# A change to a kernel

A Trainium2 kernel in raw Bass. Each change is traced through the code before it is run; then its result is given, and at the end why.

## The inputs

From the reference program:

~~~python
D_MODEL = 1024
BATCH = 1
SEQ = 256
DEPTH = 4
N_MIXERS = 3
N_CONV_LAYERS = (DEPTH + 2) // 3
N_LRU_LAYERS = (DEPTH + 1) // 3
N_MLA_LAYERS = DEPTH // 3
CONV_WIDTH = 3
LRU_WIDTH = 1280
LRU_BLOCKS = 10
LRU_BLOCK_W = LRU_WIDTH // LRU_BLOCKS
LRU_CONV_WIDTH = 4
LRU_C = 8.0
MLA_HEADS = 8
Q_LORA_RANK = 384
KV_LORA_RANK = 256
QK_NOPE_DIM = 128
QK_ROPE_DIM = 64
V_HEAD_DIM = 128
ROPE_THETA = 10000.0
Q_BLOCK = 128
D_FF = ((8 * D_MODEL // 3 + 255) // 256) * 256
NORM_EPS = 1e-6
DEPTH_2 = 2
GRID_W = 64
CTX_LEN = 256
N_MIXERS_2 = 2
N_ATT_LAYERS = (DEPTH_2 + 1) // 2
N_MLSTM_LAYERS = DEPTH_2 // 2
ATT_HEADS = 8
ATT_KV_HEADS = 2
ATT_GROUP = ATT_HEADS // ATT_KV_HEADS
ATT_HEAD_DIM = D_MODEL // ATT_HEADS
ROPE_PAIRS_PER_AXIS = ATT_HEAD_DIM // 4
MLSTM_HEADS = 4
MLSTM_V_DIM = D_MODEL // MLSTM_HEADS
MLSTM_QK_DIM = MLSTM_V_DIM // 2
MLSTM_CONV_W = 3
MLSTM_CHUNK = 64
D_FF_2 = 2816
N_MOD = 9
DEEPNORM_ALPHA = (2.0 * DEPTH_2) ** 0.25
LN_EPS = 1e-5
RMS_EPS = 1e-6
def setup_inputs(seed=0):
    out = dict(first_inputs(seed))
    for name, value in second_inputs(seed + 1).items():
        if name != "x":
            out[name + "_2"] = value
    return out
def setup_inputs(seed=0):
    import zlib
    import numpy as np
    out = dict(_drawn_inputs(seed))
    spreads = {}
    factors = {'lru_conv_b': 8.0,
     'lru_gate_a_b': 8.0,
     'lru_gate_x_b': 8.0,
     'mla_q_norm': 8.0,
     'mla_kv_norm': 8.0,
     'mla_qn_norm': 8.0,
     'mla_qr_norm': 8.0,
     'mla_kn_norm': 8.0,
     'mla_kr_norm': 8.0,
     'ctx_2': 5.026,
     'ada_b_2': 6.459,
     'att_q_gain_2': 25.854,
     'att_k_gain_2': 26.404,
     'ml_conv_w_2': 2.725,
     'ml_conv_b_2': 64.0,
     'ml_norm_g_2': 47.738}
    for name, (base, spread) in spreads.items():
        noise = np.random.default_rng([zlib.crc32(name.encode()), seed]).standard_normal(out[name].shape)
        drawn = base * np.exp(spread * noise) if base else spread * noise
        out[name] = __import__('jax').numpy.asarray(drawn.astype(out[name].dtype))
    for name, factor in factors.items():
        out[name] = (out[name] * factor).astype(out[name].dtype)
    return out
~~~

## The kernel

This version passes the check below. Parts that the changes do not touch are left out, as marked.

~~~python
from contextlib import ExitStack
import math
import numpy as np
import concourse.bass as bass
from concourse import mybir
P = 128
D = 1024
T = 256
T2 = 2 * T
KD = D // P
FF = 2816
KF = FF // P
# ... lines 13 to 15 left out
HEADS, ROPE, NOPE = 8, 64, 128
Q_RANK, KV_RANK = 384, 256
N_MOD = 9
# ... lines 19 to 23 left out
AHEAD = 3
FIRST_SPLITS = (2, 4, 6)
BANKS = 4
MOD_WIDTH = 512
MOD_GROUPS = DEPTH_2 * N_MOD * D // MOD_WIDTH
MOD_BODIES = MOD_GROUPS // DEPTH
MOD_SLOTS = 4
MOD_AFTER = {0: (0, 1), 1: (2,), 2: (3,), 3: ()}
# ... lines 32 to 58 left out
N_ML_CONST = 3 * P
class Product:
    def __init__(self, name, outs, ktiles, width, weights, row=0, cuts=None, per_chunk=1, cols=None,
                 readers=None, mods=None):
        self.name, self.outs, self.ktiles, self.width = name, outs, ktiles, width
        self.weights, self.row = weights, row
# ... lines 65 to 68 left out
        self.mods = mods
# ... lines 70 to 127 left out
class Tally:
    def __init__(self, engine, sem):
        self.engine, self.sem, self.n, self.i, self.per = engine, sem, 0, None, 0
    def at(self, n):
        return n if self.i is None else n + self.i * self.per
    def did(self, ins, by=1):
        ins.then_inc(self.sem, by)
        self.n += by
        return self.n
    def expect(self, by=1):
        self.n += by
        self.engine.wait_ge(self.sem, self.at(self.n))
        return self.n
    def need(self, n):
        if n > 0:
            self.engine.wait_ge(self.sem, self.at(n))
    def skip(self, n=1):
        self.n += n
    def link(self, ins):
        self.need(self.did(ins))
# ... lines 148 to 152 left out
def build_blocks(nc, dram, out):
    stages = plan()
    first_out, first_chunk, o, c = [], [], 0, 0
# ... lines 156 to 195 left out
    with ctx:
        def sem(name):
            return ctx.enter_context(nc.semaphore(name))
        place = [nc.sbuf_base + (-nc.sbuf_base) % 32]
        def sb(name, shape, dt=F32, at=None):
            where = place if at is None else at
            t = nc.alloc_sbuf_tensor_at(name, shape, dt, offset=where[0])
            size = 4
            for x in shape[1:]:
                size *= x
            where[0] += size + (-size) % 32
            assert where[0] <= nc.sbuf_usable_end, (name, where[0], nc.sbuf_usable_end)
            return t
# ... lines 209 to 217 left out
        mod_rows = silu[0:4, :, T:T2]
# ... lines 219 to 230 left out
        at = [region]
# ... lines 232 to 234 left out
        at = [region]
# ... lines 236 to 240 left out
        at = [region]
# ... lines 242 to 251 left out
        at = [region]
# ... lines 253 to 270 left out
        at = [region]
# ... lines 272 to 278 left out
        at = after_mla
# ... lines 280 to 284 left out
        at = [region]
        ml_const = sb("ml_const", [P, N_ML_CONST], F32, at)
        ml_pad = sb("ml_pad", [P, 2, T + 2], F32, at)
        ml_cv = sb("ml_cv", [P, 2, 2, T], F32, at)
        ml_q = sb("ml_q", [P, 4, T], F32, at)
        ml_k = sb("ml_k", [P, 4, T2], F32, at)
        ml_vt = sb("ml_vt", [P, 4, D], F32, at)
        ml_og = sb("ml_og", [P, KD, T], F32, at)
# ... lines 293 to 305 stand in the diff
        lo_split = sem("lo_split")
        part_used = sem("part_used")
        out_ready = sem("out_ready")
        read_dve = sem("read_dve")
# ... lines 310 to 316 left out
        mod_landed = [sem(f"mod_landed_{i}") for i in range(MOD_SLOTS)]
        mod_hi_split = sem("mod_hi_split")
        mod_lo_split = sem("mod_lo_split")
        mod_used = sem("mod_used")
        mod_rows_copied = sem("mod_rows_copied")
# ... lines 322 to 329 left out
        pe_ready = sem("pe_ready")
# ... lines 331 to 334 left out
        probs_ready = sem("probs_ready")
        probs_scaled = sem("probs_scaled")
        transposed = sem("transposed")
        turned = sem("turned")
# ... lines 339 to 344 stand in the diff
        stored = sem("stored")
        def const(name, n=None, rows=P):
            a = CONST_AT[name]
            return cst[0:rows, a:a + (n or CONST_SIZES[name])]
        def param(name, i=0, rows=P):
            a = PARAM_AT[name] + i
            return par[0:rows, a:a + 1]
        ones = const("ones")
# ... lines 353 to 356 left out
        def mla_norms():
            sel = [ma_const[0:32, P * n:P * n + P] for n in range(5)]
            one = [const("ident", rows=32)[:, r:r + 1].to_broadcast([32, P]) for r in range(16)]
            return ([(ma_q[:, h, :], h, False, param("qn_norm"), one[h]) for h in range(8)]
                    + [(ma_k[:, h, :], 8 + h, False, param("kn_norm"), one[8 + h]) for h in range(8)]
                    + [(ma_q[:, 8 + n, :], 16 + 2 * n, True, param("qr_norm"), sel[n]) for n in range(4)]
                    + [(ma_k[:, 8, :], 24, True, param("kr_norm"), sel[4])])
        def gqa_norms():
            one = [const("ident", rows=32)[:, r:r + 1].to_broadcast([32, P]) for r in range(16)]
# ... lines 366 to 369 left out
        def mla_units():
            units = []
            for h in range(HEADS):
                half = slice(64 * (h % 2), 64 * (h % 2) + 64)
                for i in range(2):
                    rows, keys = slice(i * P, i * P + P), (i + 1) * P
# ... lines 376 to 379 left out
        def gqa_units():
            units = []
            for h in range(HEADS):
                for i in range(4):
                    keys = slice(0, T2) if i < 2 else slice(T, T2)
                    units.append(([(ga_q[:, h, i * P:i * P + P], ga_k[:, h // 4, keys])],
# ... lines 386 to 396 left out
                groups.append(([(ga_vt[:, 2 + kt, v], kt, 0) for kt in range(2)],
                               x_hi[:, h, T:T2], x_lo[:, h, T:T2]))
            return groups
        def lat_keys(direction):
# ... lines 401 to 409 stand in the diff
            def small(dst, src):
                sp.dma_start(dst, src).then_inc(inputs_landed, 16)
            def load(k, j, i, iterations, per):
                s = stages[k]
                c = first_chunk[k] + j
# ... lines 415 to 419 left out
                if s.per_chunk > 1:
                    row, a = s.row + j, 0
                    step = per
                else:
                    row, a = s.row + tiles[0][0], tiles[0][1] * P
                    step = 4
                n = len(tiles) * P
                src = dram[s.weights][row if i is None else row + i * step, :, a:a + n]
                sp.dma_start(raw[:, c % SLOTS, 0:n], src).then_inc(landed[c % SLOTS], 16)
# ... lines 429 to 431 left out
            for k, s in enumerate(stages):
                start, count, per = bodies(k)
# ... lines 434 to 448 left out
        def _(pool):
# ... lines 450 to 453 left out
            pool.dma_start(ma_pos[:], dram["positions"].to_broadcast([P, T])).then_inc(consts_landed, 16)
# ... lines 455 to 457 left out
            pool.dma_start(ml_const[:], dram["ml_consts"]).then_inc(consts_landed, 16)
        @block.tensor
        def _(pe):
# ... lines 461 to 511 left out
            def modulation(g, o, i):
                for j in MOD_AFTER[o]:
                    n = MOD_SLOTS * g + j + 1
                    pe.wait_ge(mod_lo_split, n if i is None else n + i * MOD_SLOTS)
# ... lines 516 to 521 left out
                    m.then_inc(mod_used, 1)
                if o == 3:
                    pe.wait_ge(mod_rows_copied, g + 1 if i is None else g + 1 + i)
# ... lines 525 to 587 left out
            def attention(units, groups):
                u0, g0 = cnt["u"], cnt["g"]
                def scores(u):
                    parts, keys, _ = units[u]
                    if u >= 2:
                        pe.wait_ge(probs_ready, u0 + u - 1)
                    for n, (q, kx) in enumerate(parts):
                        m = pe.matmul(ps[:, 4 + u % 2, 0:keys], q, kx, start=(n == 0), stop=(n == len(parts) - 1))
                    m.then_inc(scores_ready, 1)
                def turn(u):
                    keys = units[u][1]
# ... lines 599 to 605 left out
                def values(g):
                    pe.wait_ge(turned, u0 + 2 * g + 2)
                    if g >= 2:
                        pe.wait_ge(operand_ready, opnd.n + g - 1)
                    parts = groups[g][0]
                    for n, (v, kt, a) in enumerate(parts):
                        m = pe.matmul(ps[:, g % 2, a:T], v, so_pt[:, g % 2, kt, a:T], start=(n == 0),
                                      stop=(n == len(parts) - 1), skip_group_check=True)
                    m.then_inc(pv_done, 1)
                scores(0)
                for u in range(len(units)):
                    if u + 1 < len(units):
                        scores(u + 1)
                    if u % 2 == 0 and u >= 2:
                        values(u // 2 - 1)
                    turn(u)
                values(len(groups) - 1)
                cnt["u"] += len(units)
                cnt["g"] += len(groups)
            def mlstm():
                from_dve.expect()
                for t in range(4):
# ... lines 628 to 657 stand in the diff
                for h in range(4):
                    from_act.expect()
                    for v in range(2):
                        m = pe.matmul(ps[:, 4 + h, 0:T], ones, ml_sq(h, v), start=(v == 0),
                                      stop=(v == 1))
                    mine.did(m)
            pe.wait_ge(inputs_landed, 48)
            for k, s in enumerate(stages):
                if s.mods == 0:
                    from_dve.expect()
                opnd.n = operands_before[k] + FRESH[s.name]
                if s.name == "mla_uq":
# ... lines 670 to 696 left out
        def _(dve):
            step = Tally(dve, dve_step)
# ... lines 699 to 703 left out
            to_pe, from_pe = Tally(dve, dve_ready), Tally(dve, pe_ready)
            to_act, from_act = Tally(dve, for_act), Tally(dve, for_dve)
            head_sq, head_sq_used = Tally(dve, head_squares), Tally(dve, head_squares_used)
            region_done = Tally(dve, region_free)
            tallies = dict(step=step, opnd=opnd, silus=silus)
            link = step.link
            cnt = dict(u=0, g=0)
            split_to = [0]
            tt, ts, stt = dve.tensor_tensor, dve.tensor_scalar, dve.scalar_tensor_tensor
            def split(c, i=None, iterations=1, per=0):
                k, j = owner[c]
                n = len(stages[k].tiles_of(j)) * P
                slot = c % SLOTS
                dve.wait_ge(hi_split, linear(lambda x: x + 1, c, per, i, iterations))
                tt(w_lo[:, slot, 0:n], raw[:, slot, 0:n], w_hi[:, slot, 0:n].bitcast(F32),
                   ALU.subtract).then_inc(lo_split, 1)
            def split_ahead(k, o):
                last = min(first_chunk[k] + stages[k].chunk_of(o)[-1] + AHEAD, n_chunks - 1)
                while split_to[0] <= last:
# ... lines 723 to 732 stand in the diff
                       ALU.subtract).then_inc(mod_lo_split, 1)
            def arrived(k, o, i=None, iterations=1):
                g = first_out[k] + o
                dve.wait_ge(out_ready, linear(lambda x: x + 1, g, 4, i, iterations))
                s = stages[k]
# ... lines 738 to 742 left out
            def next_operand(o, gain, first=False):
                from_act.expect()
                opnd.did(stt(x_lo[:, o, 0:T], res[:, o, 0:T], gain, x_hi[:, o, 0:T].bitcast(F32),
                             ALU.mult, ALU.subtract))
                from_act.expect()
                if o == 0:
                    ins = dve.tensor_copy(acc[:, 0:T], silu[:, 0, 0:T])
                else:
                    ins = tt(acc[:, 0:T], acc[:, 0:T], silu[:, o % 2, 0:T], ALU.add)
# ... lines 752 to 774 left out
            def read_out(k, o, layer, i=None, iterations=1):
# ... lines 776 to 849 left out
                elif name == "att_in":
                    dst = ga_q[:, o, :] if o < 8 else ga_k[:, o - 8, :] if o < 10 else ga_v[:, o - 10, :]
                    done_with(dve.tensor_copy(dst, bank))
                elif name == "ml_in":
                    if o == 0:
                        link(ts(ml_row[:, 0, :], bank[0:64, :], param("ml_bias_i", rows=64), None, ALU.add))
                        done_with(dve.tensor_copy(ml_row[:, 1, :], bank[64:P, :]))
                        link(ts(ml_row[:, 1, :], ml_row[:, 1, :], param("ml_bias_f", rows=64), None, ALU.add))
                    elif o < 9:
                        taps = [param("ml_conv_w", (o - 1) * 3 + j) for j in range(3)]
                        if o >= 3:
                            from_act.expect()
                        if o < 5:
                            done_with(dve.tensor_copy(ml_pad[:, 0, 1:T + 1], bank))
                            conv(ml_cv[:, o % 2, 0, :], lambda j: ml_pad[:, 0, j:j + T], taps, T,
                                 bias=param("ml_conv_b", o - 1), last=to_act.did)
                        else:
                            done_with(dve.tensor_copy(ml_pad[:, :, 1:T + 1], bank.rearrange("p (a t) -> p a t", a=2)))
                            conv(ml_cv[:, o % 2, :, :], lambda j: ml_pad[:, :, j:j + T], taps, T2,
# ... lines 869 to 874 stand in the diff
                s = stages[k]
                bank = arrived(k, o)
                w = s.width
                hs = halves(w)
                for a, b, v in hs:
                    gate = mod[:, layer, (2 + 3 * pos) * KD + o, v:v + 1]
                    ins = ts(prod[:, a:b], bank[:, a:b], gate, None, ALU.mult)
                    if b == w:
                        bank_read(k, o, ins)
                    else:
                        step.did(ins)
                link(stt(res[:, o, 0:w], res[:, o, 0:w], ALPHA, prod[:, 0:w], ALU.mult, ALU.add))
                if o == 0:
                    link(dve.tensor_copy(acc[:, 0:w], res[:, o, 0:w]))
                else:
                    ins = tt(acc[:, 0:w], acc[:, 0:w], res[:, o, 0:w], ALU.add)
# ... lines 891 to 893 left out
            def modulated(o, layer, pos, width):
                if o >= 2:
                    opnd.need(opnd.n - 1)
                for a, b, v in halves(width):
                    shift = mod[:, layer, 3 * pos * KD + o, v:v + 1]
                    scale = mod[:, layer, (3 * pos + 1) * KD + o, v:v + 1]
# ... lines 900 to 922 left out
            def log_sigmoid(x, t, n):
                link(stt(t[0], x, -1.0, x, ALU.mult, ALU.max))
                to_act.did(ts(t[0], t[0], -1.0, None, ALU.mult))
                from_act.expect()
                to_act.did(ts(t[2], t[1], 1.0, None, ALU.add))
                from_act.expect()
                link(stt(t[1], t[2], -1.0, t[1], ALU.add, ALU.subtract))
                link(dve.reciprocal(t[2], t[2]))
                link(tt(t[1], t[1], t[2], ALU.mult))
                link(tt(t[0], t[0], t[1], ALU.subtract))
                link(stt(x, x, 0.0, t[0], ALU.min, ALU.subtract))
# ... lines 934 to 969 left out
            def attention(units, groups, scale, masked):
                u0, g0 = cnt["u"], cnt["g"]
                def maximum(u):
                    keys, mask = units[u][1], units[u][2]
                    m = so_m[:, u % 2, :]
                    dve.wait_ge(scores_ready, u0 + u + 1)
                    src = ps[:, 4 + u % 2, 0:keys]
                    if u >= 2:
                        dve.wait_ge(probs_ready, u0 + u - 1)
                    if masked:
                        link(stt(so_s[:, u % 2, 0:keys], src, scale, mask, ALU.mult, ALU.add))
                        dve.tensor_reduce(m[:, 0:1], so_s[:, u % 2, 0:keys], AX.X, ALU.max,
                                          negate=True).then_inc(max_ready, 1)
                    else:
                        link(dve.tensor_reduce(m[:, 1:2], src, AX.X, ALU.max, negate=True))
                        ts(m[:, 0:1], m[:, 1:2], scale, None, ALU.mult).then_inc(max_ready, 1)
                def normalise(u):
                    keys = units[u][1]
                    dve.wait_ge(probs_ready, u0 + u + 1)
                    link(dve.reciprocal(so_m[:, u % 2, 3:4], so_m[:, u % 2, 2:3]))
                    p = so_p[:, u % 2, 0:keys]
                    ts(p, p, so_m[:, u % 2, 3:4], None, ALU.mult).then_inc(probs_scaled, 1)
# ... lines 992 to 997 left out
                        maximum(u + 1)
                    if u % 2 == 1 and u >= 3:
                        result(u // 2 - 1)
                    normalise(u)
# ... lines 1002 to 1014 stand in the diff
                        first = initial
                        for a in (T, 0):
                            d, s_, one = dst[rows, a:a + T], src[rows, a:a + T], r[3][rows, a:a + T]
                            if rev:
                                d, s_, one = d[:, ::-1], s_[:, ::-1], one[:, ::-1]
                            link(dve.tensor_tensor_scan(d, one, s_, first, ALU.mult, op))
                            end = a if rev else a + T - 1
                            first = dst[rows, end:end + 1]
                scan(r[4], r[1], 0.0, ALU.add)
                to_pe.did(tt(r[2], r[0], r[4], ALU.subtract))
# ... lines 1025 to 1069 stand in the diff
                    for v in range(2):
                        x = ml_h[:, 2 * h + v, :]
                        ins = tt(x, x, ml_den[:, 0, :], ALU.subtract)
                        (to_act.did if v else step.did)(ins)
                    to_act.need(to_act.n)
                from_pe.skip(4)
                for h in range(4):
                    from_act.expect()
                    link(dve.reciprocal(ml_q[:, h, :], ml_q[:, h, :]))
                    for v in range(2):
                        n = 2 * h + v
                        x = ml_h[:, n, :]
                        link(tt(x, x, ml_q[:, h, :], ALU.mult))
                        link(stt(x, x, param("ml_norm_g", n), ml_og[:, n, :], ALU.mult, ALU.mult))
                        to_operand(x_hi[:, n, 0:T], x_lo[:, n, 0:T], x)
            def run(k, layer, pos):
                s = stages[k]
                count = sum(bodies(k, AHEAD)[:2]) if s.name in ("ffn_in", "ffn_in_2") else 0
                if s.mods is not None:
                    count = MOD_BODIES
                def one(o, i=None, iterations=1):
                    if s.readers[o] == "act":
                        return
                    if s.name in ("ffn_out_2", "att_out", "ml_out"):
                        delta(k, o, layer, pos)
                    else:
                        read_out(k, o, layer, i, iterations)
                o = 0
                if count:
                    split_ahead(k, 0)
                    assert split_to[0] == first_chunk[k] + AHEAD + 1
                    one(0)
                    split_ahead(k, 1)
                    one(1)
                    split_modulation(s, 1)
                    split_ahead(k, 2)
                    one(2)
                    split_modulation(s, 2)
                    split_ahead(k, 3)
                    one(3)
                    split_modulation(s, 3)
                    counts = dict(step=4, opnd=2, silus=2) if s.name == "ffn_in" else dict(step=2, opnd=2, silus=0)
                    with dve.Fori(0, count - 1) as i:
# ... lines 1113 to 1120 stand in the diff
                    split_to[0] += 4 * (count - 1)
                    o = 4 * count
                for o in range(o, s.outs):
                    split_ahead(k, o)
                    one(o)
                    split_modulation(s, o)
            def modulation(m):
                dve.wait_ge(mod_turned, (m + 1) * MOD_GROUPS // DEPTH_2)
                a = PARAM_AT["ada_b"] + 72 * m
                tt(mod[:, m], ps[:, 7, 0:144].rearrange("p (n v) -> p n v", v=2),
                   par[:, a:a + 72].unsqueeze(2).to_broadcast([P, 72, 2]), ALU.add).then_inc(mod_read, 1)
                dve.wait_ge(mod_read, m + 1)
                for q in range(3):
                    x = mod[:, m, (3 * q + 1) * KD:(3 * q + 2) * KD, :]
                    link(ts(x, x, 1.0, None, ALU.add))
                    if q != 1:
                        x = mod[:, m, (3 * q + 2) * KD:(3 * q + 3) * KD, :]
                        link(ts(x, x, 0.5, None, ALU.mult))
                for q in range(3):
# ... lines 1140 to 1142 left out
                    shift, scale = mod[:, m, 3 * q * KD:(3 * q + 1) * KD, :], mod[:, m, (3 * q + 1) * KD:(3 * q + 2) * KD, :]
# ... lines 1144 to 1236 left out
        def _(act):
# ... lines 1238 to 1241 left out
            to_pe, from_pe = Tally(act, act_ready), Tally(act, pe_ready)
            from_dve, to_dve = Tally(act, for_act), Tally(act, for_dve)
# ... lines 1244 to 1248 left out
            def split(c, i=None, iterations=1, per=0):
                k, j = owner[c]
                n = len(stages[k].tiles_of(j)) * P
                slot = c % SLOTS
                v = 16 * (c // SLOTS + 1)
                act.wait_ge(landed[slot], v if i is None else v + i * (16 * (per // SLOTS)))
                before = c - SLOTS
                if before >= 0:
                    v = linear(lambda x: done[x][1], before, per, i, iterations)
                    act.wait_ge(out_ready if done[before][0] == "out" else part_used, v)
                f(w_hi[:, slot, 0:n], raw[:, slot, 0:n], ACT.Copy).then_inc(hi_split, 1)
            def split_ahead(k, o):
                last = min(first_chunk[k] + stages[k].chunk_of(o)[-1] + AHEAD, n_chunks - 1)
                while split_to[0] <= last:
                    split(split_to[0])
                    split_to[0] += 1
            def mod_load(g, j, i=None):
                if g > 0:
                    n = MOD_SLOTS * (g - 1) + j + 1
                    act.wait_ge(mod_lo_split, n if i is None else n + i * MOD_SLOTS)
                src = MOD_SLOTS * g + j
                src = dram["w_ada"][src if i is None else src + i * MOD_SLOTS]
                act.dma_start(mod_w[:, 4 * j:4 * j + 4, T:T2],
                              src.rearrange("p (a b) -> p a b", b=T)).then_inc(mod_landed[j], 16)
            def mod_split(g, j, i=None):
                act.wait_ge(mod_landed[j], 16 * (g + 1) if i is None else 16 * (g + 1) + i * 16)
                if g > 0:
                    n = MOD_SLOTS * (g - 1) + j + 1
                    act.wait_ge(mod_used, n if i is None else n + i * MOD_SLOTS)
                rows = slice(4 * j, 4 * j + 4)
                f(mod_w_hi[:, rows, :], mod_w[:, rows, T:T2], ACT.Copy).then_inc(mod_hi_split, 1)
            def modulation(s, o, i=None):
# ... lines 1281 to 1303 stand in the diff
            def next_operand(o, gain):
                to_dve.did(f(x_hi[:, o, 0:T], res[:, o, 0:T], ACT.Identity, scale=gain))
                to_dve.did(f(silu[:, o % 2, 0:T], res[:, o, 0:T], ACT.Square))
            def modulated(o, layer, pos, w):
                for a, b, v in ((0, T, 0), (T, T2, 1))[:w // T]:
                    ins = f(x_hi[:, o, a:b], res[:, o, a:b], ACT.Identity,
                            bias=mod[:, layer, 3 * pos * KD + o, v:v + 1],
                            scale=mod[:, layer, (3 * pos + 1) * KD + o, v:v + 1])
                to_dve.did(ins)
            def read_out(k, o, i=None, iterations=1, layer=0):
# ... lines 1314 to 1316 left out
                if name == "ffn_in" and o % 2 == 0:
# ... lines 1318 to 1328 left out
                elif name == "lru_gate":
                    act.wait_ge(read_dve, freed[g][1])
                    to_dve.did(f(lr_g[:, o, :], lr_g[:, o, :], ACT.Gelu_apprx_tanh))
                elif name == "ml_in" and 1 <= o < 9:
                    from_dve.expect()
                    if o < 5:
# ... lines 1335 to 1340 stand in the diff
                    if name == "lru_gates":
                        n = o // 2
                        if o % 2 == 0:
                            ins = f(lr_r[:, n, :], bank, ACT.Sigmoid, bias=param("gate_a_b", n))
                        else:
                            ins = f(lr_i[:, n, :], bank, ACT.Sigmoid, bias=param("gate_x_b", n))
                    elif name == "ffn_in_2":
                        n = o // 2
                        if n >= 2 or i is not None:
# ... lines 1350 to 1354 left out
            def layer_norm(k, w, layer, pos):
                stat.skip()
                base = sq_used.n
                for o in range(KD):
                    from_dve.expect()
# ... lines 1360 to 1366 left out
                def affine(o):
# ... lines 1368 to 1370 left out
                    return f(res[:, o, 0:w], res[:, o, 0:w], ACT.Identity, bias=param("ln_b", n),
                             scale=param("ln_g", n))
# ... lines 1373 to 1382 left out
            def log_sigmoid(t):
                from_dve.expect()
                to_dve.did(f(t[1], t[0], ACT.Exp))
                from_dve.expect()
                to_dve.did(f(t[0], t[2], ACT.Ln))
# ... lines 1388 to 1391 left out
            def head_norms(n, width):
                stat.expect()
                std.did(f(hn_rs[:, 0:width], ps[0:32, 4, 0:width], ACT.Sqrt, bias=const("eps", rows=32),
                          scale=const("row_scale", rows=32)))
                from_pe.skip(n)
            def attention(units, groups, scale, masked):
                u0, g0 = cnt["u"], cnt["g"]
                def weights(u):
                    keys = units[u][1]
                    m = so_m[:, u % 2, :]
                    act.wait_ge(max_ready, u0 + u + 1)
                    if u >= 2:
                        act.wait_ge(transposed, u0 + u - 1)
                    src = so_s[:, u % 2, 0:keys] if masked else ps[:, 4 + u % 2, 0:keys]
                    f(so_p[:, u % 2, 0:keys], src, ACT.Exp, bias=m[:, 0:1], scale=1.0 if masked else scale,
                      accum_out=m[:, 2:3]).then_inc(probs_ready, 1)
                def turn(u):
                    keys, g = units[u][1], u // 2
# ... lines 1410 to 1413 left out
                    f(so_pt[:, g % 2, 0:keys // P, a:a + P],
                      ps[:, 6 + u % 2, 0:keys].rearrange("p (k q) -> p k q", q=P), ACT.Copy).then_inc(turned, 1)
                weights(0)
                for u in range(len(units)):
                    if u + 1 < len(units):
                        weights(u + 1)
                    turn(u)
# ... lines 1421 to 1445 stand in the diff
                    for v in range(2):
                        ins = f(ml_sq(h, v), ml_h[:, 2 * h + v, :], ACT.Square)
                    to_pe.did(ins)
                for h in range(4):
                    from_pe.expect()
                    to_dve.did(f(ml_q[:, h, :], ps[:, 4 + h, 0:T], ACT.Sqrt, bias=const("eps_ln"), scale=0.5 / P))
            def run(k, layer):
                s = stages[k]
                count = sum(bodies(k, AHEAD)[:2]) if s.name in ("ffn_in", "ffn_in_2") else 0
                if s.mods is not None:
                    count = MOD_BODIES - 1
                o = 0
                if count:
# ... lines 1459 to 1462 left out
                    with act.Fori(0, count - 1) as i:
                        silus.enter(i, 2 if s.name == "ffn_in" else 0)
                        for o in range(4, 8):
                            split(first_chunk[k] + o + AHEAD, i, count - 1, 4)
                            read_out(k, o, i, count - 1)
                            modulation(s, o, i)
                        silus.leave(count - 1)
                    split_to[0] += 4 * (count - 1)
                    o = 4 * count
# ... lines 1472 to 1575 left out
    inv = (10000.0 ** (-np.arange(0, ROPE, 2, dtype=np.float32) / ROPE)).astype(np.float32)
    put("inv_freq", inv[p % 32][:, None])
    scale = np.where(p < 16, 1.0 / NOPE, 1.0 / ROPE).astype(np.float32)
# ... lines 1579 to 1591 left out
    inv = (10000.0 ** (-np.arange(32, dtype=np.float32) / 32)).astype(np.float32)
# ... lines 1593 to 1628 left out
    for kind, at in ((0, 0), (2, 32), (1, 64), (3, 96)):
# ... lines 1630 to 1661 left out
    both = np.stack([a["c_2"].reshape(KD, P), a["c_ctx_2"].reshape(KD, P)], 0)
# ... lines 1663 to 1666 left out
def kernel(**inputs):
# ... lines 1668 to 1671 left out
    dram = {n: nc.dram_tensor(f"in_{n}", v.shape, mybir.dt.from_np(v.dtype), kind="ExternalInput").ap()
# ... lines 1673 to 1678 left out
~~~

## The check

Each version is built for the chip and then run in the instruction-level simulator with its race detector on. The run must end, and the outputs must be finite and agree with the reference within bounds. A version can fail by a data race, a semaphore race, a deadlock, NaN or inf, wrong values, a read of memory that it has not written, or a refusal by the build. The simulator fills memory that was never written with NaN and refuses most reads of bytes that still belong to an earlier tile. The race detector takes semaphore waits and drains, with what follows from them, as order. Queue order serves between TensorE's matmuls and transposes, except in the row-tile case below; on another engine it does not order a compute instruction's write after an earlier compute instruction's read, whatever the distance. It also counts as data races, when nothing orders them, two engines on one PSUM bank and 32-partition quadrant, reads included; two matmuls from different row tiles of one tiling mode into one bank and quadrant; and two Pool instructions in which different Q7 cores both read or both write the same 16 partitions, the cores being counted from each operand's start partition. A wait on an engine's compute instruction covers its earlier compute instructions. Most reads of SBUF or PSUM bytes last written under another tensor's name are refused, padding included.

## Change 1, to the kernel above

~~~diff
--- before.py
+++ after.py
@@ -293,13 +293,13 @@
         ml_row = sb("ml_row", [64, 5, T2], F32, at)
         ml_col = sb("ml_col", [P, 4, 64], F32, at)
         ml_den = sb("ml_den", [P, 2, T], F32, at)
-        ml_msk = sb("ml_msk", [P, 3 * P], F32, at)
+        ml_msk = sb("ml_msk", [P, 2, 3 * P], F32, at)
         shared = at[0]
         ml_v = sb("ml_v", [P, KD, T2], F32, at)
         at = [shared]
         ml_h = sb("ml_h", [P, KD, T], F32, at)
-        ml_e = sb("ml_e", [P, 4, T], F32, at)
-        ml_pt = sb("ml_pt", [P, 4, T], F32, at)
+        ml_e = sb("ml_e", [P, 2, 4, T], F32, at)
+        ml_pt = sb("ml_pt", [P, 2, 4, T], F32, at)
         ps = ctx.enter_context(nc.psum_tensor("ps", [P, 8, 512], F32))
         landed = [sem(f"weights_landed_{i}") for i in range(SLOTS)]
         hi_split = sem("hi_split")
@@ -339,6 +339,13 @@
         pv_done = sem("pv_done")
         head_squares = sem("head_squares")
         head_squares_used = sem("head_squares_used")
+        ml_scores_ready = sem("ml_scores_ready")
+        ml_rows_ready = sem("ml_rows_ready")
+        ml_masked_ready = sem("ml_masked_ready")
+        ml_decays_ready = sem("ml_decays_ready")
+        ml_weights_ready = sem("ml_weights_ready")
+        ml_values_ready = sem("ml_values_ready")
+        ml_values_read = sem("ml_values_read")
         for_act = sem("for_act")
         for_dve = sem("for_dve")
         result_ready = sem("result_ready")
@@ -401,9 +408,11 @@
             if direction == 0:
                 return [(2, 0, T, None), (3, 0, T, None), (0, 0, T, 0), (1, P, P, 0)]
             return [(2, 0, T, None), (3, 0, T, None), (1, 0, T, P), (0, 0, P, 2 * P)]
+        ml_steps = [(h, d) for h in range(4) for d in range(2)]
+        ML_ROWS, ML_NUM, ML_DEN = (4, 7), (5, 2), (6, 3)
         def ml_sq(h, v):
             n = 2 * h + v
-            return ml_e[:, n, :] if n < 4 else ml_pt[:, n - 4, :]
+            return ml_e[:, n // 4, n % 4, :]
         block = ctx.enter_context(nc.Block())
         @block.sync
         def _(sp):
@@ -628,30 +637,42 @@
                     m = pe.transpose(ps[:, 4, 64 * t:64 * t + 64], ml_row[:, 2, t * P:t * P + P],
                                      const("ident", rows=64)[:, 0:64])
                 mine.did(m)
-                for h in range(4):
+                def scores(h):
                     if h:
-                        from_dve.expect()
+                        pe.wait_ge(ml_weights_ready, 2 * h)
                     for t in range(4):
                         m = pe.matmul(ps[:, t // 2, (t % 2) * T:(t % 2) * T + T], ml_k[:, h, t * P:t * P + P],
                                       ml_q[:, h, :], start=True, stop=True)
-                    mine.did(m)
-                    for d in range(2):
-                        from_dve.expect()
-                        row = const("ident", rows=64)[:, 32 * d + h:32 * d + h + 1].to_broadcast([64, P])
-                        pe.matmul(ps[:, 4, 0:T], row, ml_row[:, 3, 0:T], start=True, stop=True)
-                        mine.did(pe.matmul(ps[:, 4, T:T2], row, ml_row[:, 4, 0:T], start=True, stop=True))
-                        from_dve.expect()
-                        for vt in range(2):
-                            for n, (t, a, w, _) in enumerate(lat_keys(d)):
-                                pe.matmul(ps[:, 5, vt * T + a:vt * T + a + w],
-                                          ml_vt[:, t, (2 * h + vt) * P:(2 * h + vt) * P + P],
-                                          ml_pt[:, n, 0:w], start=(n == 0), stop=(n == 3), skip_group_check=True)
+                    m.then_inc(ml_scores_ready, 1)
+                def to_all(j, source, at):
+                    h, d = ml_steps[j]
+                    row = const("ident", rows=64)[:, 32 * d + h:32 * d + h + 1].to_broadcast([64, P])
+                    return pe.matmul(ps[:, ML_ROWS[j % 2], at:at + T], row, ml_row[:, source, 0:T],
+                                     start=True, stop=True)
+                from_dve.expect()
+                scores(0)
+                for j in range(2):
+                    to_all(j, 1, 0).then_inc(ml_rows_ready, 1)
+                for j, (h, d) in enumerate(ml_steps):
+                    if j >= 2:
+                        pe.wait_ge(ml_values_read, j - 1)
+                    to_all(j, 4, T)
+                    pe.wait_ge(ml_weights_ready, j + 1)
+                    for vt in range(2):
                         for n, (t, a, w, _) in enumerate(lat_keys(d)):
-                            m = pe.matmul(ps[:, 6, a:a + w], ones, ml_pt[:, n, 0:w], start=(n == 0), stop=(n == 3),
-                                          skip_group_check=True)
-                        mine.did(m)
+                            pe.matmul(ps[:, ML_NUM[j % 2], vt * T + a:vt * T + a + w],
+                                      ml_vt[:, t, (2 * h + vt) * P:(2 * h + vt) * P + P],
+                                      ml_pt[:, j % 2, n, 0:w], start=(n == 0), stop=(n == 3), skip_group_check=True)
+                    for n, (t, a, w, _) in enumerate(lat_keys(d)):
+                        m = pe.matmul(ps[:, ML_DEN[j % 2], a:a + w], ones, ml_pt[:, j % 2, n, 0:w], start=(n == 0),
+                                      stop=(n == 3), skip_group_check=True)
+                    m.then_inc(ml_values_ready, 1)
+                    if d == 1 and h < 3:
+                        scores(h + 1)
+                    if j + 2 < len(ml_steps):
+                        to_all(j + 2, 1, 0).then_inc(ml_rows_ready, 1)
                 for h in range(4):
-                    from_dve.expect()
+                    pe.wait_ge(ml_values_read, 2 * h + 2)
                     for v in range(2):
                         m = pe.matmul(ps[:, h, 0:T], ones, ml_h[:, 2 * h + v, :], start=(v == 0), stop=(v == 1))
                     mine.did(m)
@@ -723,10 +744,11 @@
                     split(split_to[0])
                     split_to[0] += 1
             def split_modulation(s, o, i=None):
-                if s.mods is None or o // 4 >= MOD_BODIES or o % 4 == 0:
+                body, o = (o - 2) // 4, (o - 2) % 4
+                if s.mods is None or not 0 <= body < MOD_BODIES:
                     return
-                for j in MOD_AFTER[o % 4 - 1]:
-                    n = MOD_SLOTS * (s.mods + o // 4) + j + 1
+                for j in MOD_AFTER[o]:
+                    n = MOD_SLOTS * (s.mods + body) + j + 1
                     dve.wait_ge(mod_hi_split, n if i is None else n + i * MOD_SLOTS)
                     rows = slice(4 * j, 4 * j + 4)
                     tt(mod_w_lo[:, rows, :], mod_w[:, rows, T:T2], mod_w_hi[:, rows, :].bitcast(F32),
@@ -869,6 +891,12 @@
                                  bias=param("ml_conv_b", o - 1), last=to_act.did)
                     else:
                         done_with(dve.tensor_copy(ml_v[:, o - 9, :], bank))
+                        if o <= 10:
+                            from_act.expect()
+                        if o == 10:
+                            ml_log_forget()
+                        elif o == 13:
+                            ml_decay_rows()
             def halves(width):
                 return [(0, T, 0)] + ([(T, T2, 1)] if width == T2 else [])
             def delta(k, o, layer, pos):
@@ -1002,13 +1030,12 @@
                 result(len(groups) - 1)
                 cnt["u"] += len(units)
                 cnt["g"] += len(groups)
-            def mlstm():
-                for _ in range(2):
-                    from_act.expect()
-                link(ts(ml_q[:], ml_q[:], P ** -0.5, None, ALU.mult))
+            def ml_log_forget():
                 r = [ml_row[:, n, :] for n in range(5)]
                 log_sigmoid(r[1], [r[2], r[3], r[4]], T2)
                 link(dve.memset(r[3], 1.0))
+            def ml_decay_rows():
+                r = [ml_row[:, n, :] for n in range(5)]
                 def scan(dst, src, initial, op):
                     for lo, rev in ((0, False), (32, True)):
                         rows = slice(lo, lo + 32)
@@ -1025,45 +1052,60 @@
                 to_pe.need(to_pe.n)
                 scan(r[1], r[2], 0.0, ALU.max)
                 to_act.did(tt(r[4][:, 0:T], r[4][:, 0:T], r[1][:, 0:T], ALU.add))
+            def mlstm():
                 from_act.expect()
+                to_pe.did(ts(ml_q[:], ml_q[:], P ** -0.5, None, ALU.mult))
                 from_pe.skip(len_transposes(4 * KD))
                 from_pe.expect()
-                link(dve.tensor_copy(ml_col[:], ps[:, 4, 0:T].rearrange("p (t r) -> p t r", t=4)))
-                to_pe.did(dve.tensor_copy(r[3][:, 0:T], r[1][:, 0:T]))
-                for h in range(4):
-                    from_pe.expect()
-                    for d in range(2):
-                        from_pe.expect()
-                        keys = lat_keys(d)
-                        n = 0
-                        for t, a, w, m in keys[2:]:
-                            ins = tt(ml_msk[:, n:n + w], ps[:, 4, a:a + w], ml_const[:, m:m + w], ALU.add)
-                            (to_act.did if n else step.did)(ins)
-                            n += w
-                        from_act.expect()
-                        for n, (t, a, w, _) in enumerate(keys):
-                            at_ = (t % 2) * T + a
-                            ins = tt(ml_pt[:, n, 0:w], ps[:, t // 2, at_:at_ + w], ml_e[:, n, 0:w], ALU.mult)
-                            (to_pe.did if n == 3 else step.did)(ins)
-                        from_pe.expect()
-                        den, inv = ml_den[:, 0, :], ml_den[:, 1, :]
-                        link(dve.tensor_copy(den, ps[:, 6, 0:T]))
-                        link(stt(inv, den, -1.0, den, ALU.mult, ALU.max))
-                        link(tt(inv, inv, ps[:, 4, T:T2], ALU.max))
-                        link(dve.reciprocal(inv, inv))
-                        by = 1 if d == 0 else 2 if h < 3 else 4
-                        for v in range(2):
-                            dst, src = ml_h[:, 2 * h + v, :], ps[:, 5, v * T:v * T + T]
-                            if d == 0:
-                                ins = tt(dst, src, inv, ALU.mult)
-                            else:
-                                link(tt(den, src, inv, ALU.mult))
-                                ins = tt(dst, dst, den, ALU.add)
-                            if v == 1:
-                                to_pe.did(ins, by)
-                                to_pe.need(to_pe.n)
-                            else:
-                                link(ins)
+                to_act.did(dve.tensor_copy(ml_col[:], ps[:, 4, 0:T].rearrange("p (t r) -> p t r", t=4)))
+                def masked(j):
+                    dve.wait_ge(ml_rows_ready, j + 1)
+                    if j >= 2:
+                        dve.wait_ge(ml_decays_ready, j - 1)
+                    n = 0
+                    for t, a, w, m in lat_keys(ml_steps[j][1])[2:]:
+                        ins = tt(ml_msk[:, j % 2, n:n + w], ps[:, ML_ROWS[j % 2], a:a + w], ml_const[:, m:m + w],
+                                 ALU.add)
+                        n += w
+                    ins.then_inc(ml_masked_ready, 1)
+                def weights(j):
+                    h, d = ml_steps[j]
+                    dve.wait_ge(ml_scores_ready, h + 1)
+                    dve.wait_ge(ml_decays_ready, j + 1)
+                    if j >= 2:
+                        dve.wait_ge(ml_values_ready, j - 1)
+                    for n, (t, a, w, _) in enumerate(lat_keys(d)):
+                        at_ = (t % 2) * T + a
+                        ins = tt(ml_pt[:, j % 2, n, 0:w], ps[:, t // 2, at_:at_ + w], ml_e[:, j % 2, n, 0:w], ALU.mult)
+                    ins.then_inc(ml_weights_ready, 1)
+                def values(j):
+                    h, d = ml_steps[j]
+                    dve.wait_ge(ml_values_ready, j + 1)
+                    den, inv = ml_den[:, 0, :], ml_den[:, 1, :]
+                    link(dve.tensor_copy(den, ps[:, ML_DEN[j % 2], 0:T]))
+                    link(stt(inv, den, -1.0, den, ALU.mult, ALU.max))
+                    link(tt(inv, inv, ps[:, ML_ROWS[j % 2], T:T2], ALU.max))
+                    link(dve.reciprocal(inv, inv))
+                    num = ps[:, ML_NUM[j % 2], :]
+                    if d == 0:
+                        step.did(tt(ml_h[:, 2 * h, :], num[:, 0:T], inv, ALU.mult))
+                        tt(ml_h[:, 2 * h + 1, :], num[:, T:T2], inv, ALU.mult).then_inc(ml_values_read, 1)
+                    else:
+                        step.did(tt(den, num[:, 0:T], inv, ALU.mult))
+                        step.did(tt(inv, num[:, T:T2], inv, ALU.mult))
+                        dve.wait_ge(ml_values_read, j)
+                        step.need(step.n)
+                        step.did(tt(ml_h[:, 2 * h, :], ml_h[:, 2 * h, :], den, ALU.add))
+                        tt(ml_h[:, 2 * h + 1, :], ml_h[:, 2 * h + 1, :], inv, ALU.add).then_inc(ml_values_read, 1)
+                    dve.wait_ge(ml_values_read, j + 1)
+                masked(0)
+                for j in range(len(ml_steps)):
+                    if j + 1 < len(ml_steps):
+                        masked(j + 1)
+                    weights(j)
+                    if j >= 1:
+                        values(j - 1)
+                values(len(ml_steps) - 1)
                 for h in range(4):
                     from_pe.expect()
                     link(ts(ml_den[:, 0, :], ps[:, h, 0:T], 1.0 / (2 * P), None, ALU.mult))
@@ -1113,8 +1155,12 @@
                         for name, t in tallies.items():
                             t.enter(i, counts[name])
                         for o in range(4, 8):
-                            split(first_chunk[k] + o + AHEAD, i, count - 1, 4)
-                            one(o, i, count - 1)
+                            if s.name == "ffn_in":
+                                one(o, i, count - 1)
+                                split(first_chunk[k] + o + AHEAD, i, count - 1, 4)
+                            else:
+                                split(first_chunk[k] + o + AHEAD, i, count - 1, 4)
+                                one(o, i, count - 1)
                             split_modulation(s, o, i)
                         for t in tallies.values():
                             t.leave(count - 1)
@@ -1281,23 +1327,20 @@
                 if s.mods is None:
                     return
                 body, o = o // 4, o % 4
-                if 1 <= body <= MOD_BODIES:
+                if o == 3 and 1 <= body <= MOD_BODIES:
                     g = s.mods + body - 1
-                    if o == 0 and g + 1 < MOD_GROUPS:
-                        mod_load(g + 1, MOD_SLOTS - 1, i)
-                    elif o == 3:
-                        n = MOD_SLOTS * (g + 1)
-                        act.wait_ge(mod_used, n if i is None else n + i * MOD_SLOTS)
-                        f(mod_rows, ps[0:4, 6, :].rearrange("p (a b) -> p a b", b=T),
-                          ACT.Copy).then_inc(mod_rows_copied, 1)
-                if body < MOD_BODIES:
-                    g = s.mods + body
-                    if o >= 2 and g + 1 < MOD_GROUPS:
-                        for j in MOD_AFTER[o - 2]:
+                    n = MOD_SLOTS * (g + 1)
+                    act.wait_ge(mod_used, n if i is None else n + i * MOD_SLOTS)
+                    f(mod_rows, ps[0:4, 6, :].rearrange("p (a b) -> p a b", b=T),
+                      ACT.Copy).then_inc(mod_rows_copied, 1)
+                if 0 <= (4 * body + o - 3) // 4 < MOD_BODIES:
+                    g = s.mods + (4 * body + o - 3) // 4
+                    if g + 1 < MOD_GROUPS:
+                        for j in MOD_AFTER[(o - 3) % 4]:
                             mod_load(g + 1, j, i)
-                    if o >= 1:
-                        for j in MOD_AFTER[o - 1]:
-                            mod_split(g, j, i)
+                if body < MOD_BODIES and o >= 1:
+                    for j in MOD_AFTER[o - 1]:
+                        mod_split(s.mods + body, j, i)
             def deviation(dst, src, n, eps):
                 stat.expect()
                 std.did(f(dst, src, ACT.Sqrt, bias=eps, scale=1.0 / n))
@@ -1335,6 +1378,13 @@
                         to_dve.did(f(ml_q[:, o - 1, :], ml_cv[:, o % 2, 0, :], ACT.Silu))
                     else:
                         to_dve.did(f(ml_k[:, o - 5, :], ml_cv[:, o % 2, :, :].rearrange("p a t -> p (a t)"), ACT.Silu))
+                elif name == "ml_in" and o in (10, 13):
+                    r = [ml_row[:, n, :] for n in range(5)]
+                    if o == 10:
+                        log_sigmoid([r[2], r[3], r[4]])
+                    else:
+                        from_dve.expect()
+                        to_dve.did(f(r[4][:, 0:T], r[4][:, 0:T], ACT.Exp, scale=-1.0))
                 elif s.readers[o] == "act":
                     act.wait_ge(out_ready, linear(lambda x: x + 1, g, 4, i, iterations))
                     bank = ps[:, g % BANKS, 0:(s.cols[o] if s.cols else s.width)]
@@ -1421,25 +1471,20 @@
                 cnt["u"] += len(units)
                 cnt["g"] += len(groups)
             def mlstm():
-                r = [ml_row[:, n, :] for n in range(5)]
-                log_sigmoid([r[2], r[3], r[4]])
+                from_pe.skip(1)
                 from_dve.expect()
-                to_dve.did(f(r[4][:, 0:T], r[4][:, 0:T], ACT.Exp, scale=-1.0))
-                from_pe.skip(1)
-                for h in range(4):
-                    from_pe.skip(1)
-                    for d in range(2):
-                        from_pe.skip(2)
-                        from_dve.expect()
-                        n_at = 0
-                        for n, (t, a, w, m) in enumerate(lat_keys(d)):
-                            if m is None:
-                                src = ps[:, 4, 0:T]
-                            else:
-                                src, n_at = ml_msk[:, n_at:n_at + w], n_at + w
-                            col = 32 * d + h
-                            ins = f(ml_e[:, n, 0:w], src, ACT.Exp, bias=ml_col[:, t, col:col + 1], scale=-1.0)
-                        to_dve.did(ins)
+                for j, (h, d) in enumerate(ml_steps):
+                    act.wait_ge(ml_masked_ready, j + 1)
+                    if j >= 2:
+                        act.wait_ge(ml_weights_ready, j - 1)
+                    n_at, col = 0, 32 * d + h
+                    for n, (t, a, w, m) in enumerate(lat_keys(d)):
+                        if m is None:
+                            src = ps[:, ML_ROWS[j % 2], 0:T]
+                        else:
+                            src, n_at = ml_msk[:, j % 2, n_at:n_at + w], n_at + w
+                        ins = f(ml_e[:, j % 2, n, 0:w], src, ACT.Exp, bias=ml_col[:, t, col:col + 1], scale=-1.0)
+                    ins.then_inc(ml_decays_ready, 1)
                 from_pe.skip(4)
                 for h in range(4):
                     from_dve.expect()
~~~

### Trace

**Step 1, inventory.**
- Allocation: `ml_msk`, `ml_e` and `ml_pt` get a two-way axis, which adds 1.5 KiB, 4 KiB and 4 KiB per partition.
- Seven semaphores are added. `ml_steps` lists 8 (h, d) pairs. `ML_ROWS` is banks (4, 7), `ML_NUM` is (5, 2), `ML_DEN` is (6, 3). `ml_sq` moves wholly into `ml_e`.
- PE `mlstm`: scores go to banks 0 and 1. `to_all` goes to banks 4/7 at columns 0:T (row 1) and T:T2 (row 4).
- DVE `split_modulation` runs one output later.
- DVE `ml_in`: two `from_act.expect()` calls at o = 9 and 10, then the log-sigmoid at 10 and the decay rows at 13.
- DVE `mlstm` becomes `masked`, `weights` and `values`. The copy of row 1 into row 3 is gone.
- DVE loop: for `ffn_in`, `one` now comes before `split`.
- ACT modulation: `mod_load` is shifted. ACT `ml_in` gains work at o = 10 and 13. ACT `mlstm` waits on the new semaphores.

**Step 2, allocation.** `ml_h` (8 KiB), `ml_e` (8 KiB) and `ml_pt` (8 KiB) start at `shared`, over `ml_v` (16 KiB). Previously the three took 16 KiB, so the end moves by 8 KiB plus 1.5 KiB for the mask. The rest of the layout is left out, so the total cannot be formed. The squares use n = 0..7, giving `ml_e[:, 0..1, 0..3, :]`, which is in range.

**Step 3, modulation.** DVE at o = 2 has body 0, index 0, and splits slots 0 and 1. At o = 3 it splits slot 2, and at o = 4 slot 3. ACT splits slots 0 and 1 at o = 1, slot 2 at o = 2 and slot 3 at o = 3, so each hi precedes its lo. ACT loads the next group's slots 0, 1 at o = 3, slot 2 at o = 4 and slot 3 at o = 5, each waiting on `mod_lo_split`. DVE supplies those at outputs 2, 3 and 4. The last body, 8, ends at DVE o = 36. ACT copies group g's rows at o = 3 of the following body, after `mod_used`. The PE call site is left out, so its exact position stays unseen. No stall shows in the printed lines.

**Step 4, the `ffn_in` order.** `split` handles chunk o + 3 while `one` needs output o. Output o needs chunks up to o, already split. The swap closes no cycle.

**Step 5, `ml_in` counts.** ACT gives 8 increments for o = 1..8. DVE takes 6 at o = 3..8, then one each at 9 and 10, for a total of 8. At o = 10 DVE's `log_sigmoid` makes 2 `to_act` increments and takes 2 back, matching ACT's function. At o = 13 DVE increments on the sum into row 4, ACT takes it and applies Exp, and DVE takes that at the start of `mlstm`. Counts balance, and row 4 is complete before `ts(ml_q...)` issues.

**Step 6, PE's entry to the loop.** Does PE know that bank 4 has been read before writing it again? PE's first `from_dve.expect()` matches `to_pe.did(tt(r[2], r[0], r[4]...))`. It then transposes into `ps[:, 4, 0:256]` and signals with `mine.did(m)`. Its second `from_dve.expect()` matches the next `to_pe.did`, which is now `to_pe.did(ts(ml_q[:], ml_q[:], P ** -0.5...))`. In DVE order, that scaling comes before `from_pe.expect()` and before `to_act.did(dve.tensor_copy(ml_col[:], ps[:, 4, 0:T]...))`.

PE then runs `scores(0)` into banks 0 and 1 with no wait, since h = 0, and `to_all(0, 1, 0)`, which writes `ps[:, 4, 0:T]`. The copy into `ml_col` waits for the transposes only. No increment made at or after that copy is waited on by PE before this write. The scaling's increment covers earlier DVE instructions, not the later copy. The removed version linked the copy and only then signalled PE through the row copy. So PE's write and DVE's read hit the same bytes of bank 4 unordered.

**Step 7, the second half of the row bank.** For j = 0 PE has raised `ml_rows_ready` to 1 after writing bank 4, and to 2 after bank 7. The loop body then starts:
`to_all(j, 4, T)` and only after it `pe.wait_ge(ml_weights_ready, j + 1)`.
For j = 0 and 1 no wait stands before `to_all(j, 4, T)` that covers the readers. DVE's `masked(0)` waits for `ml_rows_ready` 1 and reads `ps[:, 4, a:a + w]`. ACT then reads `ps[:, 4, 0:T]` for the unmasked tiles. PE writes columns 256..511 of bank 4 in the same window.

The columns are disjoint, but the Trainium skill's PSUM page says a collision goes by bank and quadrant rather than by address. The matmul writes 128 partitions, so all four quadrants are involved.

Middle trip, j = 4: the wait is `ml_values_read` 3, that is values 0..2. The rows for step 4 were written at the end of trip 2, and `masked(4)` may be reading bank 4 while `to_all(4, 4, T)` writes. The last trip, j = 7, does the same in bank 7.

**Step 8, rotation otherwise.** `to_all(j + 2, 1, 0)` at the end of trip j writes the bank whose T:T2 half `values(j)` reads as `ps[:, ML_ROWS[j % 2], T:T2]`. For j = 0, PE has waited only for `ml_weights_ready` 1, and `ml_values_ready` 1 has just been raised by PE itself. `values(0)` on DVE reads bank 4 only behind `masked(2)`, which waits for `ml_rows_ready` 3, the increment on `to_all(2, 1, 0)`. This pair is ordered.

**Step 9, the other buffers.** `masked(j)` reuses its slot after `ml_decays_ready` j - 1. ACT reuses `ml_e` after `ml_weights_ready` j - 1. DVE reuses `ml_pt` after `ml_values_ready` j - 1. Numerator and denominator banks are rewritten for j after `ml_values_read` j - 1, so step j - 2 has been read. `scores(h + 1)` waits for `ml_weights_ready` 2(h + 1), after both directions have read banks 0 and 1. In `values`, the d = 1 branch writes `inv` in place at its own element, and the additions wait for `step`. These hold.

**Step 10, could the run stop first?** `weights(0)` needs scores and decays; decays need `masked(0)`; PE in trip 0 needs weights 1. `masked(1)` needs rows 2, given before the loop. `masked(2)` needs rows 3, given at the end of trip 0 after weights 1, which DVE has issued. No cycle appears, and nothing uninitialised is read.

**Step 11, weighing.** Steps 6 and 7 each leave accesses to one PSUM bank by different engines unordered. Step 6 is met first and even touches the same bytes. Step 7 repeats through the loop. No semaphore, shape or arithmetic fault was found ahead of them. The detector should report a data race on PSUM bank 4.

Verdict before the run: it fails with a data race (chance of passing: 3 in 100).

### Result

The version failed with a data race.

~~~text
PsumBankConflict: PSUM bank conflict (core 0): DVE READ(ps) and the earlier PE WRITE(ps) both use PSUM bank 4, partitions 0-31, and nothing orders them: the earlier instruction is PE instruction #16182 and engine DVE is only synchronized with PE instructions through #16175.
Prior Instruction I-12754 :  PE Matmult out=[dt.float32@ps_set+2304:[[4096, 128], [1, 256]]] in=[dt.float32@ml_row_118_set+2048:[[2560, 64], [1, 256]], dt.float32@cst_62_set:[[517, 64], [0, 128]]] start_tensor_calc=True stop_tensor_calc=True tile_size=(64, 128) tile_position=(0, 0) 
Current Instruction I-19152 : DVE TensorCopy wait:S[pe_ready]>=61 out=[dt.float32@ml_col_119_set:[[256, 128], [1, 256]]] in=[dt.float32@ps_set+2048:[[4096, 128], [1, 256]]]  update:S[for_act]++1
~~~

## Trying a fix

Steps 6 and 7 found it: offset 2304 is bank 4 column 256, so PE #16182 is `to_all(0, 4, T)`, against the `ml_col` copy, ordered only through #16175. The copy must precede PE's release; row 4 needs another bank, since waiting for `values(j)` would deadlock with `masked(j + 2)`.

~~~diff
--- before.py
+++ after.py
@@ -633,4 +633,5 @@
                 cnt["g"] += len(groups)
             def mlstm():
+                from_act.need(from_act.n)
                 from_dve.expect()
                 for t in range(4):
@@ -648,5 +649,5 @@
                     h, d = ml_steps[j]
                     row = const("ident", rows=64)[:, 32 * d + h:32 * d + h + 1].to_broadcast([64, P])
-                    return pe.matmul(ps[:, ML_ROWS[j % 2], at:at + T], row, ml_row[:, source, 0:T],
+                    return pe.matmul(ps[:, (ML_DEN if at else ML_ROWS)[j % 2], at:at + T], row, ml_row[:, source, 0:T],
                                      start=True, stop=True)
                 from_dve.expect()
@@ -673,5 +674,5 @@
                         to_all(j + 2, 1, 0).then_inc(ml_rows_ready, 1)
                 for h in range(4):
-                    pe.wait_ge(ml_values_read, 2 * h + 2)
+                    pe.wait_ge(ml_values_read, 2 * h + 2 if h < 2 else len(ml_steps))
                     for v in range(2):
                         m = pe.matmul(ps[:, h, 0:T], ones, ml_h[:, 2 * h + v, :], start=(v == 0), stop=(v == 1))
@@ -1055,8 +1056,8 @@
             def mlstm():
                 from_act.expect()
-                to_pe.did(ts(ml_q[:], ml_q[:], P ** -0.5, None, ALU.mult))
                 from_pe.skip(len_transposes(4 * KD))
                 from_pe.expect()
                 to_act.did(dve.tensor_copy(ml_col[:], ps[:, 4, 0:T].rearrange("p (t r) -> p t r", t=4)))
+                to_pe.did(ts(ml_q[:], ml_q[:], P ** -0.5, None, ALU.mult))
                 def masked(j):
                     dve.wait_ge(ml_rows_ready, j + 1)
@@ -1085,5 +1086,5 @@
                     link(dve.tensor_copy(den, ps[:, ML_DEN[j % 2], 0:T]))
                     link(stt(inv, den, -1.0, den, ALU.mult, ALU.max))
-                    link(tt(inv, inv, ps[:, ML_ROWS[j % 2], T:T2], ALU.max))
+                    link(tt(inv, inv, ps[:, ML_DEN[j % 2], T:T2], ALU.max))
                     link(dve.reciprocal(inv, inv))
                     num = ps[:, ML_NUM[j % 2], :]
@@ -1092,5 +1093,5 @@
                         tt(ml_h[:, 2 * h + 1, :], num[:, T:T2], inv, ALU.mult).then_inc(ml_values_read, 1)
                     else:
-                        step.did(tt(den, num[:, 0:T], inv, ALU.mult))
+                        link(tt(den, num[:, 0:T], inv, ALU.mult))
                         step.did(tt(inv, num[:, T:T2], inv, ALU.mult))
                         dve.wait_ge(ml_values_read, j)
~~~

The copy now precedes the scaling that releases PE; row 4 uses spare denominator columns, protected by `ml_values_read`. Two further slips are mended: the `h = 2` mean overwrote bank 2 before `values(7)`, and `inv` was rewritten unordered after a read. `from_act.need` adds no count; it likely covers ACT's transpose copies, which the moved Exp no longer orders. Sharing the denominator bank is safe: its group clears bits, not data. Hidden transpose code remains the main risk. Chance of passing: 83 in 100.

The patched version passed the check.

The pass bears out the combined patch, which was not run on a chip. It cures the fault but gives up an overlap: `scores(0)` now waits for the `ml_col` copy too. `from_act.need` rests on left-out lines and may add unneeded order. The hunks for `h = 2` and `inv` were not tested alone. "overwrote bank 2" should read could overwrite. "row 4 needs another bank" is too strong: moving it was one cure.

## Why change 1 failed

A wait on a compute instruction covers it and its engine's earlier compute instructions, not a later copy. The rule, from the check and the Trainium skill's PSUM page, is bank × quadrant, so disjoint columns do not help. Before the change, the copy was linked and PE was signalled only by the later row copy. On a chip, an overlap raises `PSUM_COLLISION` with wrong reads, and the row-1 write could overwrite columns being copied; overlapping timing was not run.

The trace in hindsight. Step 6 decided it. It paired the copy with `to_all(0, 1, 0)`; the message names a later write to that bank, left open by the same missing wait.

Step 9 ended "These hold" but left out the closing sums. In the failing version h = 2 writes bank 2 after `ml_values_read` 6, while `values(7)` may still have to read its numerator there. The patched version waits for all eight steps. Step 9 also passed `inv` as written at its own element, but the instruction before it reads `inv`, and by the check's rule queue order on DVE does not order that read before the write. The patched version links the two. The failing run reached neither place.

Step 7 names a real further fault, but it is wrong about one reader, DVE's `masked`, in the trips after j = 0. For j = 1 it finds no wait, yet DVE issues `masked(1)` before `weights(0)`, so PE's wait for `ml_weights_ready` 1 in trip 0 covers it. For j = 4 it says `masked(4)` may still be reading. DVE issues `masked(4)` before `values(2)`, so PE's wait for `ml_values_read` 3 covers it, and the same holds for `masked(7)` in the last trip. The reader left unordered in those trips is ACT, whose exponentials read `ps[:, ML_ROWS[j % 2], 0:T]`. The patched version removes this fault, since row 4 goes to `ML_DEN` banks after `ml_values_read` j - 1. Neither result settles step 7 separately. Step 2 left the space total open and step 3 the PE call site; the patched version fits and passes with both unchanged.

To carry over. When per-step handshakes replace a linked chain across engines, list, for each PSUM bank and quadrant, the last access by every other engine before the next access, with reads, setup copies and closing reductions included, and find the wait that covers each.
